# A change to a kernel

A Trainium2 kernel in Tile. Each change is traced through the code before it is run; then its result is given, and at the end why.

## The inputs

From the reference program:

~~~python
D_MODEL = 1024
BATCH = 1
SEQ = 1024
DEPTH = 1
CHUNK = 64
HEAD_DIM = 64
N_HEADS_FOX = 8
N_HEADS_CHUNK = 8
WIDTH_FOX = N_HEADS_FOX * HEAD_DIM
WIDTH_CHUNK = N_HEADS_CHUNK * HEAD_DIM
LEFT_CHUNKS = 8
BAND_CHUNKS = LEFT_CHUNKS + 1
REL_CLIP = 128
Q_BLOCK = 128
D_FF = 2816
CONV_WIDTH = 3
LN_EPS = 1e-5
N_MOD = 6
PROJ_SIZES = (WIDTH_FOX, WIDTH_FOX, WIDTH_FOX, N_HEADS_FOX,
              WIDTH_CHUNK, WIDTH_CHUNK, WIDTH_CHUNK, D_MODEL, D_MODEL)
PROJ_COLS = sum(PROJ_SIZES)
kernel_name = "fox_chunkattn_gated_hybrid_deepnorm_adaln"
_drawn_inputs = setup_inputs
def setup_inputs(seed: int = 0) -> dict:
    key = jax.random.key(seed)
    ks = jax.random.split(key, 20)
    beta = (8.0 * DEPTH) ** -0.25
    f32 = jnp.float32
    nrm = lambda k, shape: jax.random.normal(k, shape, f32)
    col_scale = np.concatenate([
        np.ones(2 * WIDTH_FOX), beta * np.ones(WIDTH_FOX), 0.5 * np.ones(N_HEADS_FOX),
        np.ones(2 * WIDTH_CHUNK), beta * np.ones(WIDTH_CHUNK), np.ones(2 * D_MODEL)]).astype(np.float32)
    w_in = nrm(ks[2], (DEPTH, D_MODEL, PROJ_COLS)) * (D_MODEL ** -0.5) * jnp.asarray(col_scale)
    b_f = jnp.linspace(1.0, 5.0, N_HEADS_FOX, dtype=f32)[None, :] + 0.1 * nrm(ks[3], (DEPTH, N_HEADS_FOX))
    rel_bias = 0.5 * nrm(ks[4], (DEPTH, N_HEADS_CHUNK, 2 * REL_CLIP + 1))
    w_br_fox = nrm(ks[5], (DEPTH, WIDTH_FOX, D_MODEL)) * WIDTH_FOX ** -0.5
    w_br_chunk = nrm(ks[6], (DEPTH, WIDTH_CHUNK, D_MODEL)) * WIDTH_CHUNK ** -0.5
    w_out = nrm(ks[7], (DEPTH, D_MODEL, D_MODEL)) * (D_MODEL ** -0.5) * beta
    w_up = nrm(ks[8], (DEPTH, D_MODEL, 2 * D_FF)) * D_MODEL ** -0.5
    conv_w = 0.3 * nrm(ks[9], (DEPTH, CONV_WIDTH, 2 * D_FF)) + jnp.array([0.0, 0.0, 1.0], f32)[None, :, None]
    conv_b = 0.01 * nrm(ks[10], (DEPTH, 2 * D_FF))
    w_down = nrm(ks[11], (DEPTH, D_FF, D_MODEL)) * (D_FF ** -0.5) * beta
    w_ada = 0.2 * nrm(ks[12], (DEPTH, D_MODEL, N_MOD * D_MODEL)) * D_MODEL ** -0.5
    b_ada = 0.01 * nrm(ks[13], (DEPTH, N_MOD * D_MODEL))
    ln1_g = 1.0 + 0.05 * nrm(ks[14], (DEPTH, D_MODEL))
    ln1_b = 0.01 * nrm(ks[15], (DEPTH, D_MODEL))
    ln2_g = 1.0 + 0.05 * nrm(ks[16], (DEPTH, D_MODEL))
    ln2_b = 0.01 * nrm(ks[17], (DEPTH, D_MODEL))
    x = nrm(ks[0], (BATCH, SEQ, D_MODEL))
    c = nrm(ks[1], (BATCH, D_MODEL))
    return {"x": x, "c": c, "w_in": w_in, "b_f": b_f, "rel_bias": rel_bias,
            "w_br_fox": w_br_fox, "w_br_chunk": w_br_chunk, "w_out": w_out,
            "w_up": w_up, "conv_w": conv_w, "conv_b": conv_b, "w_down": w_down,
            "w_ada": w_ada, "b_ada": b_ada, "ln1_g": ln1_g, "ln1_b": ln1_b,
            "ln2_g": ln2_g, "ln2_b": ln2_b}
def setup_inputs(seed=0):
    import zlib
    import numpy as np
    out = dict(_drawn_inputs(seed))
    spreads = {}
    factors = {'rel_bias': 6.987, 'conv_b': 8.0, 'b_ada': 6.538, 'ln1_b': 5.338, 'ln2_b': 5.76}
    for name, (base, spread) in spreads.items():
        noise = np.random.default_rng([zlib.crc32(name.encode()), seed]).standard_normal(out[name].shape)
        drawn = base * np.exp(spread * noise) if base else spread * noise
        out[name] = __import__('jax').numpy.asarray(drawn.astype(out[name].dtype))
    for name, factor in factors.items():
        out[name] = (out[name] * factor).astype(out[name].dtype)
    return out
~~~

## The kernel

This version passes the check below. Parts that the changes do not touch are left out, as marked.

~~~python
import math
from itertools import chain, count, cycle
from contextlib import ExitStack
import numpy as np
import concourse.bass as bass
import concourse.tile as tile
from concourse import mybir
from concourse._compat import with_exitstack
F32 = mybir.dt.float32
F32R = mybir.dt.float32r
AF = mybir.ActivationFunctionType
ALU = mybir.AluOpType
PSUM = bass.MemoryType.PSUM
DRAM = bass.MemoryType.DRAM
P = 128
S = 1024
D = 1024
NT = S // P
KD = D // P
H = 512
DFF = 2816
NFF = DFF // P
NHEAD = 8
DH = 64
ALPHA = 2.0 ** 0.25
EPS = 1e-5
SCALE = 1.0 / math.sqrt(DH)
NEG = -1e30
BIG = 3e38
HEAD = 8
EARLY = 3
KEEP = 14
FIRST = 3
LAST = 6
ROWS = 4
@with_exitstack
def body(ctx, tc, a, out):
    nc = tc.nc
    ve, se, pe, po, sy = nc.vector, nc.scalar, nc.tensor, nc.gpsimd, nc.sync
    uid = [0]
    def nm(s):
        uid[0] += 1
        return f"{s}_{uid[0]}"
    def opened(**kw):
        cm = tc.tile_pool(reuse_waits="tile", **kw)
        return cm, cm.__enter__()
    const = ctx.enter_context(tc.tile_pool(name="const", bufs=1))
    small = ctx.enter_context(tc.tile_pool(name="small", bufs=4))
    dram = ctx.enter_context(tc.tile_pool(name="dram", bufs=1, space=DRAM))
    wp = ctx.enter_context(tc.tile_pool(name="wp", bufs=2))
    def ctile(name, shape, src=None, dt=F32):
        t = const.tile(shape, dt, name=name, tag=name)
        if src is not None:
            se.dma_start(out=t, in_=src)
        return t
# ... lines 56 to 63 left out
    cond = ctile("cond", [P, KD])
    se.activation(out=cond, in_=ccol, func=AF.Silu)
    od = dram.tile([2, 8, P, H], F32, name="od", tag="od")
    gd = dram.tile([2, 16, P, H], F32, name="gd", tag="gd")
    xd = dram.tile([NT, P, D], F32, name="xd", tag="xd")
    hx = dram.tile([KD, P, H], F32, name="hx", tag="hx")
    md = dram.tile([HEAD, 2, P, H], F32, name="md", tag="md")
    yd = dram.tile([NFF, P, S], F32, name="yd", tag="yd")
    fd = dram.tile([NHEAD * NT, P], F32, name="fd", tag="fd")
    def load_w(src, shape):
        st = wp.tile(shape, F32, name=nm("ws"), tag="ws")
        sy.dma_start(out=st, in_=src)
        return st
    def split(st, shape, pool=None):
        n = 2 if pool is None else 1
        hi = (pool or wp).tile(shape, F32R, name=nm("wh"), tag="wh", bufs=n)
        lo = (pool or wp).tile(shape, F32R, name=nm("wl"), tag="wl", bufs=n)
        se.copy(out=hi, in_=st)
        po.tensor_sub(out=lo, in0=st, in1=hi)
        return hi, lo
    def split_w(src, shape, pool=None):
        return split(load_w(src, shape), shape, pool)
    def split_scaled(pool, tag, src, row, dst, eng=None):
        st = pool.tile([P, D], F32, name=nm("ws"), tag=tag, bufs=2 if tag == "ws" else 1)
        sy.dma_start(out=st, in_=src)
        ve.tensor_tensor(out=st, in0=st, in1=row, op=ALU.mult)
        se.copy(out=dst[0], in_=st)
        (eng or po).tensor_sub(out=dst[1], in0=st, in1=dst[0])
        return dst
    def norm_scale(src):
        st = small.tile([P, 2, 6], F32, name=nm("st"), tag="st")
        ve.bn_stats(out=st[:, 0, :], in_=src[:, 0:512])
        ve.bn_stats(out=st[:, 1, :], in_=src[:, 512:1024])
        mv = small.tile([P, 2], F32, name=nm("mv"), tag="mv")
        ve.bn_aggr(out=mv, in_=st.rearrange("p a b -> p (a b)"))
        v = small.tile([P, 1], F32, name=nm("v"), tag="v")
        ve.tensor_scalar_add(v, mv[:, 1:2], EPS)
        sd = small.tile([P, 1], F32, name=nm("sd"), tag="sd")
        se.activation(out=sd, in_=mv[:, 1:2], func=AF.Sqrt, bias=epst[:, 0:1])
        y = small.tile([P, 1], F32, name=nm("y"), tag="y")
        ve.reciprocal(out=y, in_=sd)
        t = small.tile([P, 1], F32, name=nm("t"), tag="t")
        ve.scalar_tensor_tensor(out=t, in0=y, scalar=v, in1=y, op0=ALU.mult, op1=ALU.mult)
        ve.tensor_scalar(out=t, in0=t, scalar1=-0.5, scalar2=1.5, op0=ALU.mult, op1=ALU.add)
        r = small.tile([P, 1], F32, name=nm("r"), tag="r")
        ve.tensor_tensor(out=r, in0=y, in1=t, op=ALU.mult)
        return mv, r
    def normalise(dst, src, on_act=False):
        mv, r = norm_scale(src)
        if on_act:
            b = small.tile([P, 1], F32, name=nm("nb"), tag="nb")
            ve.scalar_tensor_tensor(out=b, in0=mv[:, 0:1], scalar=-1.0, in1=r, op0=ALU.mult, op1=ALU.mult)
            se.activation(out=dst, in_=src, func=AF.Identity, scale=r, bias=b)
        else:
            ve.tensor_scalar(out=dst, in0=src, scalar1=mv[:, 0:1], scalar2=r, op0=ALU.subtract, op1=ALU.mult)
    def ada_src(v, c0, n):
        return a["w_ada"][:, v * D + c0 : v * D + c0 + n].rearrange("(k p) n -> p k n", p=P)
    def ada_acc(acc, k, w):
        if k == 0:
            ve.tensor_scalar_mul(acc, w, cond[:, 0:1])
        else:
            ve.scalar_tensor_tensor(out=acc, in0=w, scalar=cond[:, k : k + 1], in1=acc, op0=ALU.mult, op1=ALU.add)
    def ada_bias(ps, v, c0, n, plus_one):
        sl = slice(v * KD + c0 // P, v * KD + (c0 + n) // P)
        ps = ps[:, 0 : n // P]
        if plus_one:
            ve.scalar_tensor_tensor(out=modc[:, sl], in0=ps, scalar=1.0, in1=bada[:, sl], op0=ALU.add, op1=ALU.add)
        else:
            ve.tensor_tensor(out=modc[:, sl], in0=ps, in1=bada[:, sl], op=ALU.add)
    def ada_fold(ps, acc, v, c0, n, plus_one):
        for j in range(n // P):
            pe.matmul(ps[:, j : j + 1], acc[:, j * P : (j + 1) * P], ones[:, 0:1], start=True, stop=True)
        ada_bias(ps, v, c0, n, plus_one)
    def ada_late(v, half, pieces, accs, psum):
        acc = None
        ws = []
        for k in range(KD + 1):
            if k < KD:
                ws.append(pieces())
                sy.dma_start(out=ws[k], in_=ada_src(v, half * H, H)[:, k : k + 1, :])
            if k > 0:
                acc = acc or accs()
                ada_acc(acc, k - 1, ws[k - 1][:, 0, :])
            if k == KD:
                ada_fold(psum(), acc, v, half * H, H, v != 3)
            yield
    def ada_row(ps, row, w, n):
        for k in range(KD):
            pe.matmul(ps[0:1, 0:n], cond[:, k : k + 1], w[:, k, :], start=k == 0, stop=k == KD - 1)
        se.copy(out=row, in_=ps[0:1, 0:n])
    def ada_turn(ps, row, v, c0, n, plus_one):
        for j in range(n // P):
            pe.matmul(ps[:, j : j + 1], row[0:1, j * P : (j + 1) * P], ones[0:1, 0:1], start=True, stop=True)
        ada_bias(ps, v, c0, n, plus_one)
    def spread_row(pool, psp, v, row):
        for half in range(2):
            ps = psp.tile([P, H], F32, name=nm("psrow"), tag="mm")
            for j in range(4):
                c = pool.tile([P, P], F32, name=nm("gc"), tag="gc", bufs=2)
                sl = v * KD + 4 * half + j
                ve.tensor_scalar_mul(c, ones, modc[:, sl : sl + 1])
                pe.matmul(ps[:, j * P : (j + 1) * P], c, ident, start=True, stop=True)
            se.copy(out=row[:, halves(half)], in_=ps)
            yield
    def transposed(psp, tag, tmpp, tiles, js, dst, sc, sh, lo_engs, hb=2):
        for i, j in enumerate(js):
            ps = psp.tile([P, H], F32, name=nm("pst"), tag=tag)
            for t in range(4):
                pe.transpose(ps[:, t * P : (t + 1) * P], tiles[t][:, j * P : (j + 1) * P], ident)
            h32 = tmpp.tile([P, H], F32, name=nm("h32"), tag="h32", bufs=hb)
            se.activation(out=h32, in_=ps, func=AF.Identity, scale=modc[:, sc * KD + j : sc * KD + j + 1],
                          bias=modc[:, sh * KD + j : sh * KD + j + 1])
            hi, lo = dst(j)
            ve.tensor_copy(out=hi, in_=h32)
            lo_engs[i % len(lo_engs)].tensor_sub(out=lo, in0=h32, in1=hi)
    def mm3(ps, wh, wl, xh, xl, start, stop):
        pe.matmul(ps, wh, xh, start=start, stop=False)
        pe.matmul(ps, wh, xl, start=False, stop=False)
        pe.matmul(ps, wl, xh, start=False, stop=stop)
    def halves(half):
        return slice(half * H, (half + 1) * H)
    h1_cm, h1p = opened(name="h1", bufs=1)
    h1h = [h1p.tile([P, S], F32R, name=f"h1h{k}", tag=f"h1h{k}") for k in range(KD)]
    h1l = [h1p.tile([P, S], F32R, name=f"h1l{k}", tag=f"h1l{k}") for k in range(KD)]
    es = ExitStack()
    pmm = es.enter_context(tc.tile_pool(name="pmm", bufs=3, space=PSUM, reuse_waits="tile"))
    pss = es.enter_context(tc.tile_pool(name="pss", bufs=2, space=PSUM, reuse_waits="tile"))
    pst = es.enter_context(tc.tile_pool(name="pst", bufs=2, space=PSUM, reuse_waits="tile"))
    pso = es.enter_context(tc.tile_pool(name="pso", bufs=1, space=PSUM, reuse_waits="tile"))
# ... lines 193 to 195 left out
    class Stream:
        def __init__(self, units):
            self.units = units
            self.parts = [(u, p) for u in range(len(units)) for p in units[u].parts]
            self.loaded, self.ready, self.live, self.age = [], {}, 0, 0
            self.pl = self.ps = self.cur = 0
            self.gen = None
        def load(self):
            if self.pl < len(self.parts) and self.pl - self.ps < 2:
                _, (src, shape) = self.parts[self.pl]
                self.loaded.append((load_w(src, shape), shape))
                self.pl += 1
                return True
            return False
        def split(self):
            if self.loaded and self.live < 2:
                u = self.parts[self.ps][0]
                self.ready.setdefault(u, []).append(split(*self.loaded.pop(0)))
                self.ps += 1
                self.live += 1
                return True
            return False
        def prime(self, u):
            while len(self.ready.get(u, [])) < len(self.units[u].parts):
                if not self.loaded:
                    self.load()
                assert self.split()
        def step(self):
# ... lines 224 to 228 left out
            if cost is None:
# ... lines 230 to 232 left out
                cost = 0.0
            else:
                self.split()
            self.load()
            return cost
        def finish(self, upto):
            while self.cur < upto:
                self.step()
    class Unit:
        def __init__(self, parts, run, cost):
            self.parts, self.run, self.cost = parts, run, cost
    zf = const.tile([P, NT, NHEAD], F32, name="zf", tag="zf")
    v_now = {}
    qk = {}
    def unit_v(br, grp):
        n = 264 if (br, grp) == (1, 0) else 256
        def run(ws):
            tiles = [ap0.tile([P, NT, P], F32R, name=nm("vs"), tag="vs", bufs=6) for _ in range(4)]
            v_now[br, grp] = tiles
            for t in range(NT):
                ps = pmm.tile([P, H], F32, name=nm("psv"), tag="mm")
                for k in range(KD):
                    wh, wl = ws[k // 4]
                    xh, xl = h1h[k][:, t * P : (t + 1) * P], h1l[k][:, t * P : (t + 1) * P]
                    r = (wh[:, k % 4, :], wl[:, k % 4, :])
# ... lines 258 to 269 left out
    def run_f(_):
        n = NT * NHEAD
        z = zf.rearrange("p t h -> p (t h)")
        na = fp.tile([P, n], F32, name="na", tag="na", bufs=1)
        mn = fp.tile([P, n], F32, name="mn", tag="mn", bufs=1)
        ve.tensor_scalar_mul(na, z, -1.0)
        ve.tensor_tensor(out=na, in0=na, in1=z, op=ALU.min)
        ve.tensor_scalar_min(mn, z, 0.0)
        se.activation(out=na, in_=na, func=AF.Exp)
        se.activation(out=na, in_=na, func=AF.Ln, bias=ones[:, 0:1])
        ve.tensor_sub(out=mn, in0=mn, in1=na)
        ps = pst.tile([P, H], F32, name="psf", tag="t")
        pe.matmul(ps[:, 0:n], tri, mn, start=True, stop=True)
        ps2 = pst.tile([P, H], F32, name="psf2", tag="t")
        pe.matmul(ps2[:, 0:n], ones, mn, start=True, stop=True)
        off = fp.tile([P, NT, NHEAD], F32, name="off", tag="off", bufs=1)
# ... lines 286 to 289 left out
        cum = fp.tile([P, NHEAD, NT], F32, name="cum", tag="cum", bufs=1)
        ve.tensor_tensor(out=cum.rearrange("p h t -> p t h"), in0=ps[:, 0:n].rearrange("p (t h) -> p t h", t=NT),
                         in1=off, op=ALU.add)
        ps3 = pst.tile([P, H], F32, name="psf3", tag="t")
        pe.transpose(ps3[0:n, 0:P], cum.rearrange("p h t -> p (h t)"), ident)
        fr = fp.tile([n, P], F32, name="fr", tag="fr", bufs=1)
        se.mul(out=fr, in_=ps3[0:n, 0:P], mul=-1.0 / SCALE)
        sy.dma_start(out=fd, in_=fr)
        yield 1.0
    def qk_tiles(ip, which):
        dst = [ap0.tile([P, S], F32R, name=nm("qm"), tag=("qs", "m1")[which], bufs=4) for _ in range(2)]
        qk.setdefault(ip, []).append(dst)
        return dst
    def qk_half(dst, w, half):
        sl = halves(half)
        ps = pmm.tile([P, H], F32, name=nm("psq"), tag="mm")
        for k in range(KD):
            mm3(ps, w[0][:, k, :], w[1][:, k, :], h1h[k][:, sl], h1l[k][:, sl], k == 0, k == KD - 1)
            if k == 3:
                yield 2.6
        for i in range(2):
            own, other = slice(i * DH, (i + 1) * DH), slice((1 - i) * DH, (2 - i) * DH)
            se.copy(out=dst[i][own, sl], in_=ps[own, :])
            ve.tensor_sub(out=dst[i][other, sl], in0=ps[own, :], in1=dst[i][own, sl])
        yield 2.6
    def unit_qk(ip, *which):
        def run(ws):
            dst = [qk_tiles(ip, w) for w in which]
            for half in range(2):
                for i in range(len(which)):
                    yield from qk_half(dst[i], ws[i], half)
        return Unit([(a["w_qk"][2 * ip + w], [P, KD, P]) for w in which], run, 10.4 * len(which))
    gates = iter([2 * c + b for c in range(KD) for b in range(2)])
    def unit_g():
        gi = next(gates)
        def run(ws):
            wh, wl = ws[0]
            for half in range(2):
                sl = halves(half)
                ps = pmm.tile([P, H], F32, name=nm("psg"), tag="mm")
# ... lines 330 to 333 left out
                sg = ap0.tile([P, H], F32, name=nm("sg"), tag="sg", bufs=2)
                se.activation(out=sg, in_=ps, func=AF.Sigmoid)
                sy.dma_start(out=gd[half, gi], in_=sg)
                yield 2.6
        return Unit([(a["w_g"][gi], [P, KD, P])], run, 10.4)
    def prep(ip, i):
# ... lines 340 to 343 left out
        m2 = ap.tile([P, S], F32R, name=nm("m2"), tag="m2", bufs=2)
        sy.dma_start(out=m2[0:DH, :].bitcast(F32), in_=m1[DH:P, :].bitcast(F32))
        sy.dma_start(out=m2[DH:P, :].bitcast(F32), in_=m1[0:DH, :].bitcast(F32))
        if br == 0:
            b = ap.tile([P, S], F32, name=nm("fb"), tag="bias")
            sy.dma_start(out=b, in_=fd.rearrange("(h t) s -> h (t s)", h=NHEAD)[h].partition_broadcast(P))
        else:
            b = ap.tile([P, 640], F32, name=nm("cb"), tag="bias")
            sy.dma_start(out=b, in_=a["rel_t"][h])
            ve.tensor_scalar_mul(b, b, 1.0 / SCALE)
            po.memset(b[0:DH, 576:640], NEG)
            po.memset(b[DH:P, 0:64], NEG)
        return q[i], m1, m2, b, br, h
    def first_block(br, qi):
        return 0 if br == 0 else max(0, qi - 4)
    def scores(hd, g, i):
        q, m1, m2, bias, br, h = hd
# ... lines 361 to 363 left out
        st = ap.tile([P, S], F32, name=nm("s"), tag="s", bufs=3)
        if nk <= H:
            parts = [(0, max(nk, 256), nk)]
        elif nk == 640 and br == 1:
            parts = [(0, 384, 384), (384, 256, 256)]
        else:
            parts = [(0, H, H), (H, max(nk - H, 256), nk - H)]
        prev = None
        for off, n, used in parts:
            ps = pss.tile([P, H], F32, name=nm("pss"), tag="s")
# ... lines 374 to 377 left out
            if br == 0:
                cut = qi * P - off
                segs = [(0, min(used, cut), bias[:, off : off + min(used, cut)])] if cut > 0 else []
                if cut < used:
                    fm = ap.tile([P, P], F32, name=nm("fm"), tag="fm", bufs=1)
                    po.tensor_tensor(out=fm, in0=bias[:, qi * P : (qi + 1) * P], in1=cmask, op=ALU.add)
                    segs.append((cut, used, fm))
            else:
                base = 640 - nk + off
                segs = [(0, used, bias[:, base : base + used])]
            for s0_, s1_, b in segs:
                mnew = small.tile([P, 1], F32, name=nm("mx"), tag="mx", bufs=8)
                ve.tensor_tensor_reduce(
                    out=st[:, off + s0_ : off + s1_], in0=ps[:, s0_:s1_], in1=b, scale=-SCALE,
                    scalar=BIG if prev is None else prev, op0=ALU.add, op1=ALU.min, accum_out=mnew,
                )
                prev = mnew
        sm = small.tile([P, 1], F32, name=nm("sm"), tag="sm")
        se.activation(out=st[:, 0:nk], in_=st[:, 0:nk], func=AF.Exp, scale=-1.0, bias=prev, accum_out=sm)
        rc = small.tile([P, 1], F32, name=nm("rc"), tag="rc")
        ve.reciprocal(out=rc, in_=sm)
        ve.tensor_scalar_mul(st[:, 0:nk], st[:, 0:nk], rc)
        return st
    def pv_span(br, g):
        j0 = first_block(br, 2 * g)
        return j0, 2 * g + 2 - j0
    def pv_tiles(br, g):
        return [
            [ap.tile([P, 4, 256], F32R, name=nm(f"pt{c}"), tag=f"pt{c}", bufs=2) for _ in range((pv_span(br, g)[1] + 3) // 4)]
            for c in range(2)
        ]
    def probs(hd, g, i, st, pt):
# ... lines 410 to 413 left out
        for j in range(j0, 2 * g + 2):
            if j < lo or j > qi:
                for c in range(2):
                    po.memset(pt[c][(j - j0) // 4][:, (j - j0) % 4, i * P : (i + 1) * P].bitcast(F32), 0.0)
        j = lo
        while j <= qi:
            r = (j - j0) % 4
            nb = min(4 - r, qi + 1 - j)
            ps = pst.tile([P, H], F32, name=nm("pst"), tag="t")
# ... lines 423 to 431 left out
    def weighted(hd, g, which, pt, o32):
# ... lines 433 to 435 left out
        ps = pso.tile([P, H], F32, name=nm("pso"), tag="o")
# ... lines 437 to 441 left out
        tmp = ap.tile([P, 256], F32, name=nm("ot"), tag="ot", bufs=1)
        se.copy(out=tmp[own, :], in_=ps[other, 0:256])
        ve.tensor_tensor(out=o32[own, g % 2 * 256 : (g % 2 + 1) * 256], in0=ps[own, 0:256], in1=tmp[own, :], op=ALU.add)
    def mod(v, half):
        return ada_late(
            v, half, lambda: ap.tile([P, 1, H], F32, name=nm("wa"), tag="wa", bufs=2),
            lambda: ap0.tile([P, H], F32, name=nm("acc"), tag="sg", bufs=2),
            lambda: pmm.tile([P, H], F32, name=nm("psada"), tag="mm"),
        )
# ... lines 451 to 464 left out
    xt = [(s1 if t < 4 else s0).tile([P, D], F32, name=f"xt{t}", tag=f"xt{t}") for t in range(NT)]
    W = 256
    def load_x(t):
        sy.dma_start(out=xt[t], in_=a["x"][t * P : (t + 1) * P, :])
    aw = {}
    def load_ada(v, c):
        aw[v, c] = s1.tile([P, KD, W], F32, name=nm("wa"), tag=f"wa{v}", bufs=3)
        sy.dma_start(out=aw[v, c], in_=ada_src(v, c * W, W))
    def small_ps():
        return pss.tile([P, H], F32, name=nm("psada"), tag="s")
    def first_turned(q, js):
        transposed(pst, "t", s0, xt[4 * q : 4 * q + 4], js, lambda j: (h1h[j][:, halves(q)], h1l[j][:, halves(q)]),
                   1, 0, (ve, ve), 4)
# ... lines 478 to 495 left out
    for c in range(4):
        row = None
        if c < ROWS:
            row = s1.tile([1, W], F32, name=nm("row"), tag="row", bufs=2)
            ada_row(small_ps(), row, aw[0, c], W)
        for v in (0, 1):
            if v or row is None:
                acc = s1.tile([P, W], F32, name=nm("acc"), tag=f"acc{v}", bufs=1)
                for k in range(KD):
                    ada_acc(acc, k, aw[v, c][:, k, :])
                ada_fold(small_ps(), acc, v, c * W, W, v == 1)
        if row is not None:
            ada_turn(small_ps(), row, 0, c * W, W, False)
        first_turned(0, (2 * c, 2 * c + 1))
    v_ws = []
    for kk in range(2):
        shape = v_unit.parts[kk][1]
        hi = fp.tile(shape, F32R, name=nm("wh"), tag=f"wh{kk}")
        lo = fp.tile(shape, F32R, name=nm("wl"), tag=f"wl{kk}")
        se.copy(out=hi, in_=v_raw[kk])
        po.tensor_sub(out=lo, in0=v_raw[kk], in1=hi)
        v_ws.append((hi, lo))
    s1_cm.__exit__(None, None, None)
    ap0 = es.enter_context(tc.tile_pool(name="attn0", bufs=4, reuse_waits="tile"))
# ... lines 520 to 537 left out
    def ensure(n):
        if n < len(steps):
            ip, i, _ = steps[n]
            if (ip, i) not in heads:
                heads[ip, i] = prep(ip, i)
    def cost_of(n):
        ip, _, g = steps[n]
        return 0.62 * pv_span(ip // 4, g)[1]
# ... lines 546 to 550 left out
    for u, (ip, _) in enumerate(plan):
# ... lines 552 to 555 left out
        for n in range(8 * u, 8 * u + 8):
# ... lines 557 to 559 left out
            for qt in range(2):
                if n + 1 < len(steps):
                    nip, ni, ng = steps[n + 1]
                    if (nip, ni) not in heads:
                        while (nip not in qk or len(qk[nip]) < 2 or stream.cur <= done + 1) and nip != ip:
                            spent += stream.step()
                        ensure(n + 1)
# ... lines 567 to 574 left out
            if g % 2 == 0:
                if i == 0:
                    o_now[ip, g // 2] = ap.tile([P, H], F32, name=nm("o32"), tag="o32", bufs=2)
# ... lines 578 to 580 left out
            if g == 1:
                m = n + 3
                if m < len(steps):
                    nip = steps[m][0]
                    if nip == ip or (nip in qk and len(qk[nip]) == 2 and stream.cur >= done + 2):
                        ensure(m)
        stream.finish(upto)
# ... lines 588 to 593 left out
    convp = g1p.tile([P, 2 * NFF, 4], F32, name="convp", tag="convp")
    se.dma_start(out=convp, in_=a["conv_p"])
    g1row = g1p.tile([P, D], F32, name="g1row", tag="g1row")
    o_cm, op_ = opened(name="o", bufs=1, side="right")
    def load_o(half, pool, tag, bufs):
        os_ = {}
        for i in (4, 6, 2, 0):
            st = pool.tile([P, 2, H], F32, name=nm("ost"), tag=tag, bufs=bufs)
            sy.dma_start(out=st, in_=od[half, i : i + 2].rearrange("b p s -> p b s"))
            hi = op_.tile([P, 2, H], F32R, name=nm("oh"), tag=f"oh{i}")
            lo = op_.tile([P, 2, H], F32R, name=nm("ol"), tag=f"ol{i}")
            se.copy(out=hi, in_=st)
            ve.tensor_sub(out=lo, in0=st, in1=hi)
            for b in range(2):
                os_[i + b] = (hi[:, b, :], lo[:, b, :])
        return os_
# ... lines 610 to 613 left out
    def operands(pool, name):
        return [[pool.tile([P, H], F32R, name=f"{name}{c}{k}", tag=f"{name}{c}{k}") for c in range(2)] for k in range(4)]
    ha_cm, hap = opened(name="ha", bufs=1)
    h_11, h_11p12 = operands(hap, "ha"), operands(hap, "hb")
    mxp = ctx.enter_context(tc.tile_pool(name="mxp", bufs=6, space=PSUM, reuse_waits="tile"))
    mxt_cm, mxt = opened(name="mxt", bufs=2, space=PSUM)
    mxb_cm, mxb = opened(name="mxb", bufs=2)
    mx_cm, mx = opened(name="mx", bufs=2)
    slots = count()
    raws = {}
    def raw(c, b, pool, tag, eng=sy):
        if (c, b) not in raws:
            st = pool.tile([P, KD, P], F32, name=nm("ws"), tag=tag, bufs=2)
            eng.dma_start(out=st, in_=a["w_up"][2 * c + b])
            raws[c, b] = [st[:, 0:4, :], st[:, 4:8, :]]
        return raws[c, b]
    def operand(slot, tmp, x, y=None, op=None, eng=ve, lo=po):
        w = slot([P, 2, 4, P], F32R)
        if y is not None:
            t = tmp.tile([P, 4, P], F32, name=nm("wt"), tag="ht", bufs=2)
            eng.tensor_tensor(out=t, in0=x, in1=y, op=op)
            x = t
        se.copy(out=w[:, 0], in_=x)
        lo.tensor_sub(out=w[:, 1], in0=x, in1=w[:, 0])
        return w
    def product(w, h):
        ps = mxp.tile([P, H], F32, name=nm("psu"), tag="mm")
        for k in range(4):
            mm3(ps, w[:, 0, k, :], w[:, 1, k, :], h[k][0], h[k][1], k == 0, k == 3)
        return ps
    def head_slot(shape, dt):
        tag = ("wh", "wl")[next(slots) % 2]
        return wp.tile(shape, dt, name=nm(tag), tag=tag)
    readied = []
    def ready(c):
        if c < HEAD:
            b12, b22 = raw(c, 1, wp, "ws")
            lo = ve if c >= EARLY else po
            readied.append((operand(head_slot, mxb, b12, b22, ALU.subtract, po, lo), operand(head_slot, mxb, b22, lo=lo)))
    def head(c):
        w3, w5 = readied.pop(0)
        for i, ps in ((1, product(w3, h_11)), (0, product(w5, h_11p12))):
            t = mxb.tile([P, H], F32, name=nm("mc"), tag="h32", bufs=4)
            se.copy(out=t, in_=ps)
            se.dma_start(out=md[c, i], in_=t)
        ready(c + 2)
    if True:
        def merge(half, os_, beside):
            ms = []
            held = {}
            def branch(c, b):
                if c not in held:
                    sg = mx.tile([P, 2, H], F32, name=nm("sgl"), tag="sgl", bufs=2)
                    sy.dma_start(out=sg, in_=gd[half, 2 * c : 2 * c + 2].rearrange("b p s -> p b s"))
                    held[c] = (split_w(a["w_br"][c], [P, KD, P], mx if c % 3 == 2 else None), sg)
                (bh, bl), sg = held[c]
                ps = mxp.tile([P, H], F32, name=nm("psb"), tag="mm")
                for k in range(4):
                    kk = 4 * b + k
                    mm3(ps, bh[:, kk, :], bl[:, kk, :], os_[kk][0], os_[kk][1], k == 0, k == 3)
                ve.tensor_tensor(out=sg[:, b, :], in0=ps, in1=sg[:, b, :], op=ALU.mult)
            for c in range(KD):
                branch(c, 1)
                branch(c, 0)
                sg = held.pop(c)[1]
                ve.tensor_tensor(out=sg[:, 0, :], in0=sg[:, 0, :], in1=sg[:, 1, :], op=ALU.add)
                mh = mx.tile([P, H], F32R, name=nm("mh"), tag=f"mh{c}", bufs=1)
                ml = mx.tile([P, H], F32R, name=nm("ml"), tag=f"ml{c}", bufs=1)
                se.copy(out=mh, in_=sg[:, 0, :])
                ve.tensor_sub(out=ml, in0=sg[:, 0, :], in1=mh)
                ms.append((mh, ml))
                for _ in range(2):
                    next(beside, None)
            return ms
        def mix(half, ms, beside, wide=None):
            ps = [
                [(mxt if t == 3 else mxp).tile([P, H], F32, name=nm("psm"), tag="tt" if t == 3 else "mm") for _ in range(2)]
                for t in range(4)
            ]
            def add(t, k, w):
                mh, ml = ms[k]
                ts = slice(t * P, (t + 1) * P)
                for n in range(2):
                    ns = halves(n)
                    pe.matmul(ps[t][n], mh[:, ts], w[0][:, ns], start=k == 0, stop=False)
                    pe.matmul(ps[t][n], mh[:, ts], w[1][:, ns], start=False, stop=False)
                    pe.matmul(ps[t][n], ml[:, ts], w[0][:, ns], start=False, stop=k == KD - 1)
            late = []
            tags = cycle(("ws", "ws", "wh", "wl") if wide else ("ws",))
            for k in (0, 1, 2, 3, 4, 5, 6, 7) if wide else range(KD):
                last = wide and k >= KD - 4
                pool = wide if last else wp
                w = split_scaled(mx, next(tags), a["w_out"][k], g1row,
                                 [pool.tile([P, D], F32R, name=nm(g), tag=g) for g in ("wh", "wl")], po if last else ve)
                if last:
                    late.append((k, w))
                    continue
                for t in range(4):
# ... lines 712 to 718 left out
        def residual(half, ps):
            xs = []
            for t in range(4):
                tt = 4 * half + t
                xx = mx.tile([P, D], F32, name=nm("xr"), tag="xr", bufs=4)
                sy.dma_start(out=xx, in_=a["x"][tt * P : (tt + 1) * P, :])
                xs.append(xx)
            for t in range(4):
                for n in range(2):
                    ns = halves(n)
                    ve.scalar_tensor_tensor(out=xs[t][:, ns], in0=xs[t][:, ns], scalar=ALPHA, in1=ps[t][n],
                                            op0=ALU.mult, op1=ALU.add)
            return xs
        def norms(half, xs, xn):
            for xx in xs:
                normalise(xx, xx, True)
                ve.tensor_tensor(out=xx, in0=xx, in1=l1g, op=ALU.mult)
                yield
            for t in range(4):
                po.tensor_tensor(out=xs[t], in0=xs[t], in1=l1b, op=ALU.add)
                sy.dma_start(out=xd[4 * half + t], in_=xs[t])
                yield
            for xx in xs:
                x2 = mxb.tile([P, D], F32, name=nm("x2"), tag="x2", bufs=4)
                normalise(x2, xx, True)
                xn.append(x2)
                yield
        def turned(tiles, j):
            ps = mxt.tile([P, H], F32, name=nm("pst"), tag="tt")
            for t in range(4):
                pe.transpose(ps[:, t * P : (t + 1) * P], tiles[t][:, j * P : (j + 1) * P], ident)
            h32 = mxb.tile([P, H], F32, name=nm("h32"), tag="h32", bufs=4)
            se.activation(out=h32, in_=ps, func=AF.Identity, scale=modc[:, 4 * KD + j : 4 * KD + j + 1],
                          bias=modc[:, 3 * KD + j : 3 * KD + j + 1])
            return h32
        def put(dst, x, y=None, op=None, e=(ve, ve, po), pool=mxb, n=2):
            if y is not None:
                t = pool.tile([P, H], F32, name=nm("ht"), tag="ht", bufs=n)
                e[0].tensor_tensor(out=t, in0=x, in1=y, op=op)
                x = t
            (e[1].copy if e[1] is se else e[1].tensor_copy)(out=dst[0], in_=x)
            e[2].tensor_sub(out=dst[1], in0=x, in1=dst[0])
        def turned_0(tiles):
            for j in range(4):
                x, y = turned(tiles, j), turned(tiles, j + 4)
                se.dma_start(out=hx[j], in_=x)
                se.dma_start(out=hx[j + 4], in_=y)
                put(h_11[j], x, e=(None, se, ve))
                put(h_11p12[j], x, y, ALU.add, (ve, ve, po))
        def turned_1(tiles):
            for j in range(4):
                h11, h12 = [th.tile([P, H], F32, name=nm("hf"), tag="hf", bufs=4) for _ in range(2)]
                sy.dma_start(out=h11, in_=hx[j])
                sy.dma_start(out=h12, in_=hx[j + 4])
                x, y = turned(tiles, j), turned(tiles, j + 4)
                put(h_11p22[j], h11, y, ALU.add, (ve, se, po), th, 6)
                put(h_21p22[j], x, y, ALU.add, (ve, se, po), th, 6)
                put(h_21m11[j], x, h11, ALU.subtract, (ve, se, ve), th, 6)
                put(h_22[j], y, e=(None, se, ve))
                put(h_12m22[j], h12, y, ALU.subtract, (po, se, ve), th, 6)
        beside = iter(chain((None,) * 5, spread_row(mxb, mxp, 2, g1row)))
        m0 = merge(0, o0, beside)
        o1 = load_o(1, wp, "ws", 2)
        l1g = mx.tile([P, D], F32, name="l1g", tag="l1g", bufs=1)
        l1b = mx.tile([P, D], F32, name="l1b", tag="l1b", bufs=1)
        sy.dma_start(out=l1g, in_=a["ln1_g"].partition_broadcast(P))
        sy.dma_start(out=l1b, in_=a["ln1_b"].partition_broadcast(P))
        ps0 = mix(0, m0, iter(()))
        x0, x1 = [], []
        beside = norms(0, residual(0, ps0), x0)
        m1 = merge(1, o1, beside)
        for _ in beside:
            pass
        turned_0(x0)
        o_cm.__exit__(None, None, None)
        wide_cm, wide = opened(name="wide", bufs=4, side="right")
        ps1 = mix(1, m1, iter(()), wide)
        ready(0)
        ready(1)
        beside = norms(1, residual(1, ps1), x1)
        for c in range(EARLY):
            head(c)
        for _ in beside:
            pass
    mx_cm.__exit__(None, None, None)
    wide_cm.__exit__(None, None, None)
    hb_cm, hbp = opened(name="hb", bufs=1, side="right")
    h_11p22, h_21p22, h_21m11, h_22, h_12m22 = [operands(hbp, f"hc{i}") for i in range(5)]
    th_cm, th = opened(name="th", bufs=2)
    turned_1(x1)
    g2row = g1p.tile([P, D], F32, name="g2row", tag="g1row")
    beside = spread_row(th, mxp, 5, g2row)
    for c in range(EARLY, HEAD):
        head(c)
        next(beside, None)
    for _ in beside:
        pass
    raws.clear()
    th_cm.__exit__(None, None, None)
    mxb_cm.__exit__(None, None, None)
    mxt_cm.__exit__(None, None, None)
    cv_cm, cvp = opened(name="cv", bufs=1, space=PSUM)
    ff_cm, ff = opened(name="ff", bufs=2)
    def slot(shape, dt):
        i = next(slots) % 10
        if i in (0, 5):
            return wp.tile(shape, dt, name=nm("wh"), tag="wh")
        if i in (1, 6):
            return wp.tile(shape, dt, name=nm("wl"), tag="wl")
        return ff.tile(shape, dt, name=nm("wx"), tag="wx", bufs=6)
    fu_cm, fu = opened(name="fu", bufs=2)
    u = [fu.tile([P, S + 2], F32, name=f"u{b}", tag=f"u{b}", bufs=1) for b in range(2)]
    for b in range(2):
        po.memset(u[b][:, 0:2], 0.0)
    (ua0, ua1), (uv0, uv1) = [(u[b][:, 2 : H + 2], u[b][:, H + 2 : S + 2]) for b in range(2)]
    def conv(c, b):
        cp = convp[:, 2 * c + b, :]
        y = fu.tile([P, S], F32, name=nm("y"), tag=f"y{b}", bufs=2 - b)
        ps = cvp.tile([P, S], F32, name=nm("pcv"), tag="cv")
        se.activation(out=ps, in_=u[b][:, 2 : S + 2], func=AF.Identity, scale=cp[:, 2:3], bias=cp[:, 3:4])
        for d in (1, 2):
            ve.scalar_tensor_tensor(out=ps if d == 1 else y, in0=u[b][:, 2 - d : S + 2 - d], scalar=cp[:, 2 - d : 3 - d],
                                    in1=ps, op0=ALU.mult, op1=ALU.add)
        return y
    pending = []
    def stored():
        while pending:
            c, ya = pending.pop()
            sy.dma_start(out=yd[c], in_=ya)
    def up(c):
        b12, b22 = raw(c, 1, ff, "ws")
        b11, b21 = raw(c, 0, wp if c not in order[:2] else ff, "ws")
        stored()
        if c < HEAD:
            sy.dma_start(out=uv0, in_=md[c, 0])
            sy.dma_start(out=uv1, in_=md[c, 1])
        else:
            m3 = product(operand(slot, ff, b12, b22, ALU.subtract), h_11)
            se.copy(out=uv1, in_=m3)
            m5 = product(operand(slot, ff, b22), h_11p12)
            se.copy(out=uv0, in_=m5)
        m1 = product(operand(slot, ff, b11, b22, ALU.add), h_11p22)
        ve.tensor_sub(out=ua0, in0=m1, in1=uv0)
        ve.tensor_tensor(out=uv0, in0=uv0, in1=uv1, op=ALU.add)
        ve.tensor_tensor(out=uv1, in0=m1, in1=uv1, op=ALU.add)
        m2 = product(operand(slot, ff, b11), h_21p22)
        se.copy(out=ua1, in_=m2)
        ve.tensor_sub(out=uv1, in0=uv1, in1=m2)
        m6 = product(operand(slot, ff, b11, b12, ALU.add), h_21m11)
        ve.tensor_tensor(out=uv1, in0=m6, in1=uv1, op=ALU.add)
        yv = conv(c, 1)
        m4 = product(operand(slot, ff, b21, b11, ALU.subtract), h_22)
        ve.tensor_tensor(out=ua1, in0=m4, in1=ua1, op=ALU.add)
        ve.tensor_tensor(out=ua0, in0=m4, in1=ua0, op=ALU.add)
        m7 = product(operand(slot, ff, b21, b22, ALU.add), h_12m22)
        ve.tensor_tensor(out=ua0, in0=m7, in1=ua0, op=ALU.add)
        ya = conv(c, 0)
        se.activation(out=ya, in_=ya, func=AF.Silu)
        ve.tensor_tensor(out=ya, in0=ya, in1=yv, op=ALU.mult)
        pending.append((c, ya))
    order = [c for p in zip(range(HEAD), range(HEAD, 2 * HEAD)) for c in p] + list(range(2 * HEAD, NFF))
    for c in order:
        up(c)
    cv_cm.__exit__(None, None, None)
    mxt_cm, mxt = opened(name="mxt2", bufs=2, space=PSUM)
    def load_down(dh, dl, c):
        st = wp.tile([P, D], F32, name=nm("ws"), tag="ws")
        sy.dma_start(out=st, in_=a["w_down"][order[c]])
        se.copy(out=dh, in_=st)
        po.tensor_sub(out=dl, in0=st, in1=dh)
        return dh, dl
    def load_g(st, gh, gl, c, half, eng):
        sy.dma_start(out=st, in_=yd[order[c], :, halves(half)])
        se.copy(out=gh, in_=st)
        eng.tensor_sub(out=gl, in0=st, in1=gh)
        return gh, gl
    def down(ps, t, g, d, start, stop, ns=(0, 1)):
        ts = slice(t * P, (t + 1) * P)
        for n in ns:
            pe.matmul(ps[n], g[0][:, ts], d[0][:, halves(n)], start=start, stop=False)
            pe.matmul(ps[n], g[0][:, ts], d[1][:, halves(n)], start=False, stop=False)
            pe.matmul(ps[n], g[1][:, ts], d[0][:, halves(n)], start=False, stop=stop)
    def banks():
        return [[(mxt if t == 3 else mxp).tile([P, H], F32, name=nm("psd"), tag="tt" if t == 3 else "mm") for _ in range(2)]
                for t in range(4)]
    ps = banks()
    firsts = []
    for c in range(FIRST):
        w = slot([P, 2, H], F32R)
        g = load_g(ff.tile([P, H], F32, name=nm("gs"), tag="ws", bufs=2), w[:, 0], w[:, 1], c, 0, po)
        firsts.append((g, load_down(slot([P, D], F32R), slot([P, D], F32R), c)))
    stored()
    for c in range(FIRST):
        for t in range(4):
            down(ps[t], t, *firsts[c], c == 0, False)
    hb_cm.__exit__(None, None, None)
    fu_cm.__exit__(None, None, None)
    ff_cm.__exit__(None, None, None)
    ha_cm.__exit__(None, None, None)
    with tc.tile_pool(name="dn", bufs=2, reuse_waits="tile") as dn:
        downs = {}
        fixed = [FIRST + 2, FIRST + 3]
        def next_down(c):
            if c in fixed:
                dh, dl = [wp.tile([P, D], F32R, name=nm("dd"), tag=tag) for tag in ("wh", "wl")]
            else:
                d = dn.tile([P, 2, D], F32R, name=nm("dd"), tag="dd", bufs=KEEP)
                dh, dl = d[:, 0], d[:, 1]
            downs[c] = load_down(dh, dl, c)
        def next_g(c, half):
            return load_g(dn.tile([P, H], F32, name=nm("gs"), tag="gs", bufs=2),
                          dn.tile([P, H], F32R, name=nm("gh"), tag="gh", bufs=LAST + 1),
                          dn.tile([P, H], F32R, name=nm("gl"), tag="gl", bufs=LAST + 1), c, half, ve)
        def residual_2(t, ps):
            y = dn.tile([P, D], F32, name=nm("yt"), tag="yt", bufs=4)
            sy.dma_start(out=y, in_=xd[t])
            for n in range(2):
                ns = halves(n)
                z = dn.tile([P, H], F32, name=nm("z"), tag="z", bufs=2)
                ve.tensor_tensor(out=z, in0=ps[n], in1=g2row[:, ns], op=ALU.mult)
                ve.scalar_tensor_tensor(out=y[:, ns], in0=y[:, ns], scalar=ALPHA, in1=z, op0=ALU.mult, op1=ALU.add)
            return y
        def finish(t, y):
            if t < NT - 1:
                normalise(y, y, True)
                (po if t == NT - 2 else ve).tensor_tensor(out=y, in0=y, in1=l2g, op=ALU.mult)
                po.tensor_tensor(out=y, in0=y, in1=l2b, op=ALU.add)
                sy.dma_start(out=out[t * P : (t + 1) * P, :], in_=y)
            else:
                mv, r = norm_scale(y)
                ve.scalar_tensor_tensor(out=y, in0=y, scalar=mv[:, 0:1], in1=l2g, op0=ALU.subtract, op1=ALU.mult)
                for n in range(2):
                    ns = halves(n)
                    ve.scalar_tensor_tensor(out=y[:, ns], in0=y[:, ns], scalar=r, in1=l2b[:, ns], op0=ALU.mult, op1=ALU.add)
                    (sy, se)[n].dma_start(out=out[t * P : (t + 1) * P, ns], in_=y[:, ns])
        for c in range(FIRST, NFF):
# ... lines 955 to 958 left out
        l2g = dn.tile([P, D], F32, name="l2g", tag="l2g", bufs=1)
        l2b = dn.tile([P, D], F32, name="l2b", tag="l2b", bufs=1)
        sy.dma_start(out=l2g, in_=a["ln2_g"].partition_broadcast(P))
        sy.dma_start(out=l2b, in_=a["ln2_b"].partition_broadcast(P))
        ys = [residual_2(t, ps[t]) for t in range(4)]
        ring = [c for c in range(FIRST, NFF) if c not in fixed]
        kept = ring[-KEEP:]
        again = list(range(FIRST)) + ring[:-KEEP]
        turn = kept[: len(again)] + fixed + kept[len(again) : KEEP - LAST] + again + kept[KEEP - LAST :]
        ps = banks()
        for i, c in enumerate(turn[:-LAST]):
# ... lines 970 to 974 left out
            if i < 4:
                finish(i, ys[i])
        gs = [next_g(c, 1) for c in turn[-LAST:]]
        for t in range(4):
            for ns in ((0, 1),) if t < 3 else ((0,), (1,)):
                for i, c in enumerate(turn[-LAST:]):
                    down(ps[t], t, gs[i], downs[c], False, i == LAST - 1, ns)
            finish(4 + t, residual_2(4 + t, ps[t]))
    mxt_cm.__exit__(None, None, None)
    g1_cm.__exit__(None, None, None)
def layout(inputs):
    f = {k: np.asarray(v) for k, v in inputs.items()}
    w_in = f["w_in"][0]
    def stationary(w, starts):
        k = w.shape[0] // P
        w4 = np.stack([w[:, s : s + P] for s in starts])
        return w4.reshape(len(starts), k, P, P).transpose(0, 2, 1, 3)
# ... lines 992 to 1009 left out
    r["w_down"] = f["w_down"][0].reshape(NFF, P, D)
    cp = np.stack([f["conv_w"][0][0], f["conv_w"][0][1], f["conv_w"][0][2], f["conv_b"][0]], axis=-1)
    r["conv_p"] = cp.reshape(2, NFF, P, 4).transpose(2, 1, 0, 3).reshape(P, 2 * NFF, 4)
    r["w_ada"] = f["w_ada"][0]
    r["b_ada"] = f["b_ada"][0]
# ... lines 1015 to 1025 left out
def kernel(**inputs):
# ... lines 1027 to 1030 left out
    aps = {
        k[3:]: nc.dram_tensor(k, v.shape, mybir.dt.from_np(v.dtype), kind="ExternalInput").ap()
        for k, v in arrays.items()
    }
    out = nc.dram_tensor("out_0", (S, D), F32, kind="ExternalOutput").ap()
# ... lines 1036 to 1040 left out
~~~

## The check

Each version is built for the chip and then run in the instruction-level simulator with its race detector on. The run must end, and the outputs must be finite and agree with the reference within bounds. A version can fail by a data race, a semaphore race, a deadlock, NaN or inf, wrong values, a read of memory that it has not written, or a refusal by the build. The simulator fills memory that was never written with NaN and refuses most reads of bytes that still belong to an earlier tile. Tile gives a tile its slot at its first write; tiles of one tag take their slots in the order in which the code first writes them, while other ready work may be reordered; a deadlock over slots is found when the kernel is built. The race detector takes semaphore waits and drains, with what follows from them, as order. Queue order serves between TensorE's matmuls and transposes, except in the row-tile case below; on another engine it does not order a compute instruction's write after an earlier compute instruction's read, whatever the distance. It also counts as data races, when nothing orders them, two engines on one PSUM bank and 32-partition quadrant, reads included; two matmuls from different row tiles of one tiling mode into one bank and quadrant; and two Pool instructions in which different Q7 cores both read or both write the same 16 partitions, the cores being counted from each operand's start partition. A wait on an engine's compute instruction covers its earlier compute instructions. Most reads of SBUF or PSUM bytes last written under another tensor's name are refused, padding included.

## Change 1, to the kernel above

~~~diff
--- before.py
+++ after.py
@@ -653,7 +653,10 @@
     def head(c):
         w3, w5 = readied.pop(0)
         for i, ps in ((1, product(w3, h_11)), (0, product(w5, h_11p12))):
-            t = mxb.tile([P, H], F32, name=nm("mc"), tag="h32", bufs=4)
+            if c < EARLY:
+                t = mxb.tile([P, H], F32, name=nm("mc"), tag="h32", bufs=4)
+            else:
+                t = hbp.tile([P, H], F32, name=nm("mc"), tag="mc", bufs=2)
             se.copy(out=t, in_=ps)
             se.dma_start(out=md[c, i], in_=t)
         ready(c + 2)
@@ -806,6 +809,9 @@
     h_11p22, h_21p22, h_21m11, h_22, h_12m22 = [operands(hbp, f"hc{i}") for i in range(5)]
     th_cm, th = opened(name="th", bufs=2)
     turned_1(x1)
+    raws.clear()
+    raw(0, 1, hbp, "fs")
+    raw(0, 0, hbp, "fs")
     g2row = g1p.tile([P, D], F32, name="g2row", tag="g1row")
     beside = spread_row(th, mxp, 5, g2row)
     for c in range(EARLY, HEAD):
@@ -813,7 +819,6 @@
         next(beside, None)
     for _ in beside:
         pass
-    raws.clear()
     th_cm.__exit__(None, None, None)
     mxb_cm.__exit__(None, None, None)
     mxt_cm.__exit__(None, None, None)
@@ -831,14 +836,17 @@
     for b in range(2):
         po.memset(u[b][:, 0:2], 0.0)
     (ua0, ua1), (uv0, uv1) = [(u[b][:, 2 : H + 2], u[b][:, H + 2 : S + 2]) for b in range(2)]
-    def conv(c, b):
+    def conv(c, b, gate=None):
+        y = fu.tile([P, S], F32, name=nm("y"), tag=f"y{b}", bufs=2 - b)
         cp = convp[:, 2 * c + b, :]
-        y = fu.tile([P, S], F32, name=nm("y"), tag=f"y{b}", bufs=2 - b)
         ps = cvp.tile([P, S], F32, name=nm("pcv"), tag="cv")
         se.activation(out=ps, in_=u[b][:, 2 : S + 2], func=AF.Identity, scale=cp[:, 2:3], bias=cp[:, 3:4])
         for d in (1, 2):
-            ve.scalar_tensor_tensor(out=ps if d == 1 else y, in0=u[b][:, 2 - d : S + 2 - d], scalar=cp[:, 2 - d : 3 - d],
-                                    in1=ps, op0=ALU.mult, op1=ALU.add)
+            ve.scalar_tensor_tensor(out=ps if d == 1 or b == 0 else y, in0=u[b][:, 2 - d : S + 2 - d],
+                                    scalar=cp[:, 2 - d : 3 - d], in1=ps, op0=ALU.mult, op1=ALU.add)
+        if b == 0:
+            se.activation(out=ps, in_=ps, func=AF.Silu)
+            ve.tensor_tensor(out=y, in0=ps, in1=gate, op=ALU.mult)
         return y
     pending = []
     def stored():
@@ -846,8 +854,8 @@
             c, ya = pending.pop()
             sy.dma_start(out=yd[c], in_=ya)
     def up(c):
-        b12, b22 = raw(c, 1, ff, "ws")
-        b11, b21 = raw(c, 0, wp if c not in order[:2] else ff, "ws")
+        b12, b22 = raw(c, 1, hbp, "fs")
+        b11, b21 = raw(c, 0, *((wp, "ws") if c not in order[:2] else (hbp, "fs")))
         stored()
         if c < HEAD:
             sy.dma_start(out=uv0, in_=md[c, 0])
@@ -872,10 +880,7 @@
         ve.tensor_tensor(out=ua0, in0=m4, in1=ua0, op=ALU.add)
         m7 = product(operand(slot, ff, b21, b22, ALU.add), h_12m22)
         ve.tensor_tensor(out=ua0, in0=m7, in1=ua0, op=ALU.add)
-        ya = conv(c, 0)
-        se.activation(out=ya, in_=ya, func=AF.Silu)
-        ve.tensor_tensor(out=ya, in0=ya, in1=yv, op=ALU.mult)
-        pending.append((c, ya))
+        pending.append((c, conv(c, 0, yv)))
     order = [c for p in zip(range(HEAD), range(HEAD, 2 * HEAD)) for c in p] + list(range(2 * HEAD, NFF))
     for c in order:
         up(c)
@@ -905,7 +910,7 @@
     firsts = []
     for c in range(FIRST):
         w = slot([P, 2, H], F32R)
-        g = load_g(ff.tile([P, H], F32, name=nm("gs"), tag="ws", bufs=2), w[:, 0], w[:, 1], c, 0, po)
+        g = load_g(hbp.tile([P, H], F32, name=nm("gs"), tag="fs", bufs=2), w[:, 0], w[:, 1], c, 0, po)
         firsts.append((g, load_down(slot([P, D], F32R), slot([P, D], F32R), c)))
     stored()
     for c in range(FIRST):
~~~

### Trace

1. The diff in order.
 - `head`: for `c >= EARLY` the evacuation tile moves from `mxb` tag `h32` to `hbp` tag `mc`, `[P, H]` F32, 2 slots of 2 KiB.
 - After `turned_1(x1)`: `raws.clear()` moves here, then `raw(0, 1, hbp, "fs")` and `raw(0, 0, hbp, "fs")` are added, 2 slots of 4 KiB.
 - The old `raws.clear()` after the loop `for c in range(EARLY, HEAD)` is deleted.
 - `conv`: `y` is created earlier, and a `gate` argument is added. For `b == 0` the second tap writes PSUM, and Silu and the gate product follow.
 - `up`: `raw` now names `hbp`/`fs` instead of `ff`/`ws`. The tail calls `conv(c, 0, yv)`.
 - `firsts`: `gs` staging moves to `hbp` tag `fs`.

2. `mc` tiles. Is `hbp` bound when `head` uses it? Heads 0 to 2 run before `hb_cm, hbp = opened(...)` and take the `mxb` branch. Heads 3 to 7 run after it. Each tile is written by `se.copy(out=t, in_=ps)` and read by `se.dma_start(out=md[c, i], in_=t)`; ten tiles rotate through two slots, each with one reader. This closes.

3. `conv` operands. For `b == 0` the steps are: ScalarE writes `ps`, VectorE adds taps 1 and 0 in place in `ps`, ScalarE applies Silu PSUM to PSUM, and VectorE multiplies `ps` by `gate` from SBUF into `y`. All writes to PSUM are F32, and every VectorE instruction has one PSUM tensor input, which the Trainium skill (PSUM) allows. Each step depends on the same `ps` tile, so Tile orders the two engines on its banks. The product is silu(conv) times `yv`, the same formula as the removed lines. `gate` is `yv` from `conv(c, 1)`, written before it is read.

4. `y` rotation. `y1` has one slot, and its last reader is the gate product of the same `up`. `y0` has two slots, and its reader is the store in the next `stored()`. Moving the `fu.tile` line changes nothing, since a slot is taken at the first write. This closes.

5. `fs` rotation at the start. `(0,1)` and `(0,0)` take the two slots and are read in `up(0)`. `up(8)` then writes `(8,1)` and `(8,0)`; their waits are on `up(0)`'s operand reads, which depend on neither. `up(1)` writes `(1,1)`. The `gs` tiles `[P, H]` fit the 4 KiB slots, and `hb_cm.__exit__` stands after the `firsts` loop. These uses close.

6. What does the moved clear leave in `raws`? `raw` loads only under `if (c, b) not in raws`. Before the clear, `ready(0)`, `ready(1)` and heads 0 to 2 have cached `(0,1)` to `(4,1)`. The clear drops them, and the added lines put in `(0,1)` and `(0,0)`.

7. The loop `for c in range(EARLY, HEAD)` runs after the clear.
 - `head(3)` ends with `ready(5)`, which calls `raw(5, 1, wp, "ws")` and caches a `wp` tile.
 - `head(4)` caches `(6,1)`.
 - `head(5)` caches `(7,1)`.
 - `head(6)` and `head(7)` call `ready(8)` and `ready(9)`, which fail `c < HEAD`.
 With the old clear deleted, these three keys survive into the `up` loop.

8. Who reads them later? `order` begins 0, 8, 1, 9, 2, 10, 3, 11, 4, 12, 5, 13, 6, 14, 7. At `up(5)`, `raw(5, 1, hbp, "fs")` finds the key, ignores its pool arguments and returns the old `wp` tile. `up(5)` skips the `c >= HEAD` branch, and its first read of that tile is `operand(slot, ff, b11, b22, ALU.add)`. `up(6)` and `up(7)` do the same with `(6,1)` and `(7,1)`.

9. Can the two `ws` slots hold these? The sequence in `wp` tag `ws` is (3,1), (4,1), (5,1), (6,1), (7,1), (1,0), (9,0), (2,0), and so on to (5,0). Tiles (3,1) and (4,1) are freed by their `ready` operands, since `up(3)` and `up(4)` reload into `fs`. Then (5,1) holds one slot and (6,1) the other. A tile's release depends on all its accessors, so (5,1) is held until `up(5)` has read it and (6,1) until `up(6)` has.

10. Can `up(5)` run before (7,1) gets a slot, by reordering? Its first operand also needs `b11`, which is `raw(5, 0, wp, "ws")`. That tile is of the same tag, and its first write comes after the first writes of (7,1), (1,0), (9,0) and others. First writes within a tag follow code order, so (5,0) waits on (7,1). Then (7,1) waits on a release by (5,1) or (6,1), (5,1) waits on `up(5)`, and `up(5)` waits on (5,0). The cycle closes on itself, and `up(6)` is bound the same way through (6,0). No schedule escapes it.

11. Would stale bytes be read instead? That would need the slot to be handed over before the late readers, but the release waits for every accessor. The slot is withheld, so the cycle is met rather than an overwritten read.

12. Space. Growth in the `hb` phase is 8 KiB of `fs` plus 4 KiB of `mc`, beside `th`, `mxb`, `ha` and `wp`. The printed pools there are 92 KiB for `hb`, 21 for `th`, 29 for `mxb`, 32 for `ha` and 24.25 for `wp`: 198.25 × 1024 = 203008 bytes. `g1row` and `convp` add 4800. Against about 208 KiB this leaves about 5,000 bytes for `const` and `small`, whose declarations are partly left out. The total cannot be formed, so a refusal for space stays possible but unproved. In the later phase `ff` loses the 8 KiB that `fs` gains.

13. Weighing. The gate rewrite, `mc` and the `fs` prefetch close on their own lines. The certain fault is the early `raws.clear()`, which leaves (5,1), (6,1) and (7,1) cached from a two-slot tag. The forecast is that the build's slot scheduling finds a deadlock at the first write of (7,1). The tight space sum is a lesser, unproved risk.

Verdict before the run: it deadlocks (chance of passing: 3 in 100).

### Result

The version deadlocked.

~~~text
DeadlockException: Deadlock detected!
Tile ws_2435_10684 (needed by I-10685, InstDMACopy from kernel.py::627) is waiting for a slot of tag 'ws' of pool 'wp' (bufs=2); all of that tag's slots are held by ws_2409_10572, ws_2422_10628.
Tile ws_2465_10885 (needed by I-10886, InstDMACopy from kernel.py::627) is waiting for a slot of tag 'fs' of pool 'hb' (bufs=2); all of that tag's slots are held by ws_2403_10535, ws_2404_10537.
If the tiles on a line above must be live at the same time, raise bufs= for their tag or give some of them another tag.
  line 1041, in kernel: with tile.TileContext(nc) as tc:
~~~

## Trying a fix

Steps 7 to 10 found this fault: ws_2435 is (7,1), and ws_2409 and ws_2422 are (5,1) and (6,1). The fs line follows: ws_2465, (8,1), waits behind prefetched ws_2403 and ws_2404. A repair must drop the three keys and keep (0,1) and (0,0).

~~~diff
--- before.py
+++ after.py
@@ -820,4 +820,6 @@
     for _ in beside:
         pass
+    for c in range(EARLY + 2, HEAD):
+        del raws[c, 1]
     th_cm.__exit__(None, None, None)
     mxb_cm.__exit__(None, None, None)
~~~

The heads cache exactly (5,1), (6,1) and (7,1) after the early clear, so each deletion finds its key. The calls up(5) to up(7) then load into fs, and each wp tile is released after its ready operands. The prefetched pair stays cached. No tile is added. What remains is the space sum of step 12, with about 5,000 bytes left for partly unprinted pools, or an fs or conv fault that the deadlock hid; both seem less likely than a pass. Chance of passing: 83 in 100.

The patched version passed the check.

The run confirms that dropping the three keys cures the fault with the prefetch kept; the patched version was not run on a chip. Nothing of the change is given up: chunks 5 to 7 are loaded again, as before it. "No tile is added" is false: `raw(c, 1, hbp, "fs")` makes three more tiles, though no slot. "Must drop" is too strong: the message offers more `bufs` or another tag. `ready` could drop each key.

## Why change 1 failed

`raw` ignores its pool arguments when the key exists, so a surviving entry gives a later reader the old tile, and a tile's slot is kept until its last accessor is done. The rule that first writes of a tag follow code order comes from the check's text; with it, a late reader can wait on a load queued behind its own tile. Before the change, `raws.clear()` after the loop left `ready` as the last reader of those tiles.

On a chip. The build stops while the instructions are being ordered, so no program exists and nothing reaches a chip.

The trace in hindsight. Steps 7 to 10 decided it, and they hold.

Step 5 closed the `fs` rotation in isolation. The message also shows that tag waiting, a likely follow-on that the trace did not forecast: the reads of `up(0)` are not as free as that step took them to be.

Step 12's open doubt is settled: the patched version keeps the same `mc` and `fs` slots and passes, so the space fits. That doubt rested on left-out `const` declarations. The `conv` rewrite and `mc` also stand in the patched version.

To carry over. When a cache of loaded tiles is cleared earlier, list every call that refills it before the next consumer, and count the tiles then kept for late readers against the tag's slots, including later tiles of that tag that those readers need.
